# A change to a kernel

A Trainium2 kernel in raw Bass. Each change is traced through the code before it is run; then its result is given, and at the end why.

## The inputs

From the reference program:

~~~python
D_MODEL = 1024
BATCH = 1
SEQ = 256
DEPTH = 2
N_MIXERS = 2
N_MLSTM = (DEPTH + 1) // 2
N_HGRN = DEPTH // 2
CHUNK = 64
M_HEADS = 8
M_DV = D_MODEL // M_HEADS
M_DQK = M_DV // 2
M_QK = M_HEADS * M_DQK
M_V = M_HEADS * M_DV
M_PROJ = 2 * M_QK + 2 * M_V + 2 * M_HEADS
CONV_K = 4
IGATE_CAP = 15.0
HG_EXPAND = 128
HG_HEADS = D_MODEL // HG_EXPAND
HG_DK = HG_EXPAND
HG_DV = D_MODEL // HG_HEADS
HG_PROJ = 2 * HG_HEADS * HG_DK + 2 * D_MODEL
D_FF = 2816
N_EXPERTS = 8
TOP_K = 2
D_FF_EXPERT = D_FF // 2
EPS = 1e-6
NEG = -1e30
F_FLOOR = 1e-30
DEPTH_2 = 1
MEM_LEN = 256
MOBA_HEADS = 8
MOBA_HEAD_DIM = 64
MOBA_BLOCK = 256
MOBA_TOPK = 3
FOX_HEADS = 8
FOX_HEAD_DIM = 64
MEM_HEADS = 4
MEM_HEAD_DIM = 128
Q_BLOCK = 128
ROPE_THETA = 500000.0
ROPE_FRACTION_DIV = 4
N_BRANCHES = 3
D_FF_2 = ((-((-8 * D_MODEL) // 3)) + 255) // 256 * 256
NORM_EPS = 1e-6
MOBA_WIDTH = MOBA_HEADS * MOBA_HEAD_DIM
FOX_WIDTH = FOX_HEADS * FOX_HEAD_DIM
MEM_WIDTH = MEM_HEADS * MEM_HEAD_DIM
def setup_inputs(seed=0):
    out = dict(first_inputs(seed))
    for name, value in second_inputs(seed + 1).items():
        if name != "x":
            out[name + "_2"] = value
    return out
def setup_inputs(seed=0):
    import zlib
    import numpy as np
    out = dict(_drawn_inputs(seed))
    spreads = {}
    factors = {'norm1_w': 3.685,
     'norm2_w': 2.859,
     'm_i_bias': 8.0,
     'm_conv_b': 8.0,
     'm_norm_w': 6.537,
     'h_norm_w': 4.588,
     'g_q_moba_2': 4.199,
     'g_k_moba_2': 5.651,
     'g_q_fox_2': 4.697,
     'g_k_fox_2': 4.615,
     'g_q_mem_2': 8.0,
     'g_k_mem_2': 8.0,
     'g_mem_2': 5.847,
     'b_forget_2': 32.272}
    for name, (base, spread) in spreads.items():
        noise = np.random.default_rng([zlib.crc32(name.encode()), seed]).standard_normal(out[name].shape)
        drawn = base * np.exp(spread * noise) if base else spread * noise
        out[name] = jnp.asarray(drawn.astype(out[name].dtype))
    for name, factor in factors.items():
        out[name] = (out[name] * factor).astype(out[name].dtype)
    return out
~~~

## The kernel

This version passes the check below. Parts that the changes do not touch are left out, as marked.

~~~python
from contextlib import ExitStack
import numpy as np
import concourse.bass as bass
from concourse import mybir
SEQ, D = 256, 1024
KT = D // 128
TT = SEQ // 128
M_HEADS, M_DQK, M_DV = 8, 64, 128
M_QK, M_V = M_HEADS * M_DQK, M_HEADS * M_DV
H_HEADS, H_D = 8, 128
D_FF, N_EXPERTS = 2816, 8
D_GROUP = D_FF // 2
# ... lines 13 to 15 left out
F_FLOOR = 1e-30
BIG = 1e30
A_HEADS, A_D, C_HEADS, C_D = 8, 64, 4, 128
N_RAW, N_HL = 3, 3
# ... lines 20 to 26 stand in the diff
C_COLS = C_LEVEL + (LEVELS + 1) * 128
BRANCHES = ((0, A_HEADS, A_D, True, False), (A_HEADS, A_HEADS, A_D, True, True),
            (2 * A_HEADS, C_HEADS, C_D, False, False))
NORMED = ((0, 0, A_D, 0, 0, 0), (1, A_D, A_D, 0, 1, 1), (None, 4 * A_D + C_D, C_D, 2, 1, 2),
          (3, 2 * A_D, A_D, 1, 0, 3), (4, 3 * A_D, A_D, 1, 1, 4), (6, 4 * A_D, C_D, 2, 0, 6))
# ... lines 32 to 39 stand in the diff
HEAD_OF = tuple((b, h) for b, (_, n, _, _, _) in enumerate(BRANCHES) for h in range(n))
# ... lines 41 to 47 left out
ATT_UNITS = (gate_units(0) + gate_units(1) + gate_units(2)
# ... lines 49 to 58 left out
def starts_later(slot):
# ... lines 60 to 67 stand in the diff
M_SLOTS = ("a", "aw", "aw", "a", "aw", "a", "aw", "", "")
# ... lines 69 to 76 left out
def t_bank_s(gh):
# ... lines 78 to 83 stand in the diff
    row, col = np.arange(128)[:, None], np.arange(128)[None, :]
    c[:, C_CAUSAL:C_CAUSAL + 128] = np.where(col > row, -BIG, 0.0)
    c[:, C_CAUSALT:C_CAUSALT + 128] = np.where(row > col, BIG, 0.0)
    rot = A_D // 4
    half = rot // 2
# ... lines 89 to 99 left out
    for lev in range(LEVELS):
# ... lines 101 to 105 left out
def build(nc, t, out):
    fp, fr, bf, i32 = mybir.dt.float32, mybir.dt.float32r, mybir.dt.bfloat16, mybir.dt.int32
    ALU, ACT, AX = mybir.AluOpType, mybir.ActivationFunctionType, mybir.AxisListType
    ctx = ExitStack()
    with ctx:
# ... lines 111 to 113 left out
        def sem(name):
            return ctx.enter_context(nc.semaphore(name))
# ... lines 116 to 120 left out
        AH = sb("AH", [128, KT, SEQ], fr)
        AL = sb("AL", [128, KT, SEQ], fr)
        HH = sb("HH", [128, 12, SEQ], fr)
        HL = sb("HL", [128, 12, SEQ], fr)
        acc = sb("acc", [128, 3, UNIT])
        TS = sb("TS", [128, TT, D])
        GB = sb("GB", [128, 2, D])
        Z = sb("Z", [128, 10240])
        cst = sb("cst", [128, C_COLS])
# ... lines 130 to 132 left out
        vec = sb("vec", [128, 128])
# ... lines 134 to 140 left out
        ident = cst[:, C_ID:C_ID + 128]
        ps = ctx.enter_context(nc.psum_tensor("ps", [128, 8, 512], fp))
        ss, rs = col[:, 0:16], col[:, 16:32]
# ... lines 144 to 150 left out
        lbc = col[:, 120:136]
# ... lines 152 to 163 left out
        w_used = sem("w_used")
        ada_used = sem("ada_used")
        ada_sum, gate_in = sem("ada_sum"), sem("gate_in")
        ps_free = sem("ps_free")
# ... lines 168 to 174 left out
        sq_done = sem("sq_done")
# ... lines 176 to 192 stand in the diff
        e_silu, e_prod, e_tp, e_hidden = sem("e_silu"), sem("e_prod"), sem("e_tp"), sem("e_hidden")
# ... lines 194 to 205 left out
        og = tok(Z[:, 4352:6400])
# ... lines 207 to 209 left out
        hv = tok(Z[:, 2048:4096])
        at = Z[:, 6400:8448].rearrange("p (g n) -> p g n", g=16)
        ax = Z[:, 8448:9472].rearrange("p (h n) -> p h n", h=H_HEADS)
# ... lines 213 to 219 stand in the diff
        fwb = Z[:, 4096:5120]
        gate_bias = [[GB[:, 0, :], GB[:, 1, :]], [Z[:, 5120:6144], Z[:, 8448:9472]]]
# ... lines 222 to 242 left out
        h_in, h_out = wview(t["h_w_in"][0]), wview(t["h_w_out"][0])
# ... lines 244 to 280 left out
        E_COLS = [(512 * c, min(512, D_GROUP - 512 * c)) for c in range(3)]
        E_JOBS = [4 * E_COLS[j // 4][1] for j in range(12)] + JOBS[12:]
        LEAD = 2
        def at_least(eng, s, v):
            if not isinstance(v, int) or v > 0:
                eng.wait_ge(s, v)
        block = ctx.enter_context(nc.Block())
        @block.sync
        def _(sp):
# ... lines 290 to 297 left out
            def t_unit(w, wm, c0, n):
                slot = load(w, wm[:, 0:KT, c0:c0 + n], KT * n, lambda r: r.rearrange("p (k n) -> p k n", k=KT))
                u, _ = w.next_unit()
                w.free_at[slot] = (w_lo, u + 1)
            def m_unit(w, wm, k0, nk, c0, n=512):
                slot = load(w, wm[:, k0:k0 + nk, c0:c0 + n], nk * n, lambda r: r.rearrange("p (k n) -> p k n", k=nk))
                u, _ = w.next_unit()
                w.free_at[slot] = (w_lo, u + 1)
# ... lines 306 to 309 left out
            def m_matrix(w, wm, c0, chunks, kts=KT):
                for c in range(chunks):
                    for k0 in range(0, kts, 4):
                        m_unit(w, wm, k0, 4, c0 + 512 * c)
# ... lines 314 to 330 left out
            def half(w, names, e, side=lambda j: None):
                g, u, d = (t[n][0] for n in names)
                cut = slice(e * D_GROUP, (e + 1) * D_GROUP) if isinstance(e, int) else bass.ds(e * D_GROUP, D_GROUP)
# ... lines 334 to 336 left out
            units = [lambda c=c: t_unit(w, m_in, 256 * c, 256) for c in range(4)]
# ... lines 338 to 346 left out
            for unit in units[taken:]:
                unit()
# ... lines 349 to 358 stand in the diff
            sp.wait_ge(heads_done, 2)
# ... lines 360 to 387 left out
        @block.gpsimd
# ... lines 389 to 399 stand in the diff
            pool.wait_ge(x_ready, 6)
            pool.memset(Y, 0.0).then_inc(sum_clear, 1)
        @block.scalar
        def _(act):
            steps = [0]
            def link(ins):
                steps[0] += 1
                ins.then_inc(act_step, 1)
                act.wait_ge(act_step, steps[0])
            act.dma_start(cst[:, C_ID:C_ID + 128], t["shape_consts"][:, C_ID:C_ID + 128]).then_inc(cst_in, 16)
# ... lines 410 to 420 left out
            act.activation(cond[:, :], vec[:, V_C:V_C + 8], ACT.Silu).then_inc(cond_set, 1)
            act.dma_start(cst[:, C_ID + 128:], t["shape_consts"][:, C_ID + 128:]).then_inc(cst_in, 16)
            def hi(w, n=UNIT):
                s, full = w.next_raw()
                u, h = w.next_unit()
                act.wait_ge(raw_full[s], full)
                at_least(act, w_used, u - N_HL + 1)
                act.activation(whi[:, h, 0:n], raw_at[s][:, 0:n], ACT.Copy).then_inc(w_hi, 1)
            def his(w, k):
                for _ in range(k):
                    hi(w)
# ... lines 432 to 435 left out
            def root(n, c0=0):
                roots[0] += 1
                act.wait_ge(root_in, roots[0])
                act.activation(rs[:, c0:c0 + n], rs[:, c0:c0 + n], ACT.Sqrt).then_inc(root_out, 1)
# ... lines 440 to 458 left out
            def head_squares(i, h):
                return act.activation(flatA[:, 0:128], TS[:, i, 128 * h:128 * h + 128], ACT.Square,
                                      accum_out=ss[:, 8 * i + h:8 * i + h + 1])
# ... lines 462 to 587 left out
            for slot in range(M_HEADS + 1):
                if slot in (3, 7):
                    output_gate(slot // 4)
                if slot < M_HEADS:
# ... lines 592 to 596 left out
                    act.activation(em[:, h % 2, 256:384], ps[:, bank, 256:384], ACT.Exp, bias=gcol[:, 1, h:h + 1],
                                   scale=-1.0).then_inc(m_exp, 1)
# ... lines 599 to 620 left out
            for _ in range(LEAD):
                hi(w)
# ... lines 623 to 660 stand in the diff
            squares(X)
            second_half(scl, mod[:, 2, :], split=False)
            act.dma_start(fwb, t["final_norm_w"].rearrange("(o n) -> o n", o=1).to_broadcast([128, D])).then_inc(late_in, 16)
            act.wait_ge(g_vec, 3)
            act.activation(mm2[:, 3, :], mm2[:, 2, :], ACT.Exp).then_inc(g_act, 1)
# ... lines 666 to 670 left out
            def experts(tiles):
                base = steps[0]
# ... lines 673 to 683 left out
            act.wait_ge(mem_in, 16)
# ... lines 685 to 691 stand in the diff
            squares(X)
            his(w, 2)
            second_half(vec[:, V_GMIX:V_GMIX + 8])
            for j in range(7):
                his(w, 2)
                if j == 0:
                    act.wait_ge(g_vec, 4)
                    link(act.activation(frow[:, 2, :], frow[:, 1, :], ACT.Exp, scale=-1.0))
                    act.activation(frow[:, 2, :], frow[:, 2, :], ACT.Ln, bias=1.0).then_inc(g_act, 1)
                if j in NORM_BEHIND:
# ... lines 702 to 704 left out
                    src = mkv[:, 0] if NORMED[n][0] is None else qkv[:, NORMED[n][0]]
                    act.activation(tok(GB[:, 0, :]), src, ACT.Square).then_inc(sq_done, 1)
                    root(2 * (512 // NORMED[n][2]))
            first_unit = w.unit - LEAD
            def exponential(gh):
                _, _, dh, causal, _ = BRANCHES[HEAD_OF[gh][0]]
# ... lines 711 to 745 left out
        def _(pe):
            w = Walk()
            stage = [0]
            def pair(w):
                p, bank = w.next_pair()
                at_least(pe, ps_free, p - 3)
                return bank
# ... lines 753 to 757 left out
            def input_half(q):
# ... lines 759 to 765 stand in the diff
                wl = wlo[:, h, 0:KT * n].rearrange("p (k n) -> p k n", k=KT)
                for f in range(n // 128):
                    for k in range(KT):
                        if k % 4 == 0:
# ... lines 770 to 777 stand in the diff
                pe.wait_ge(w_lo, u + 1)
                wh = whi[:, h, 0:nk * n].rearrange("p (k n) -> p k n", k=nk)
                wl = wlo[:, h, 0:nk * n].rearrange("p (k n) -> p k n", k=nk)
                for i in range(tiles):
                    for k in range(nk):
                        kk = k0 + k
# ... lines 784 to 789 stand in the diff
                    bank = pair(w)
                    for k0 in range(0, kts, 4):
                        m_unit(w, bank, k0, 4, kts, sh, sl, s0)
            def keep_busy(w, n, bank=None):
                if bank is None:
                    at_least(pe, ps_free, w.pair - 3)
                    bank = 2 * w.pb
                for _ in range(n):
                    pe.matmul(ps[:, bank, 0:SEQ], ident, ones[:, :], start=True, stop=True)
            def transposes(w, before=0):
                stage[0] += 1
                keep_busy(w, before)
                pe.wait_ge(ts_ready, stage[0])
# ... lines 803 to 809 left out
            def new_input(whole=False):
                inputs[0] += 1
                if whole:
                    halves_in[0] = 2 * inputs[0]
                    pe.wait_ge(a_ready, halves_in[0])
# ... lines 815 to 1006 left out
            pe.wait_ge(ps_free, PAIR_HEADS)
# ... lines 1008 to 1022 left out
            ada_gates(w, (0, 1, 2))
# ... lines 1024 to 1065 stand in the diff
            bank = pair(w)
# ... lines 1067 to 1171 left out
            def stream_half(u, i):
# ... lines 1173 to 1183 left out
                sh, sl, s0, kts = (AH, AL, k0, KT) if kind == "g" else (HH, HL, 4 * b, 4)
# ... lines 1185 to 1188 left out
                if i == 1:
                    ins.then_inc(w_used, 1)
            for slot in range(ATT_SLOTS):
                halves = att_halves(slot)
# ... lines 1193 to 1201 left out
            for u in range(ATT_INSIDE, len(ATT_UNITS)):
                for i in range(TT):
                    stream_half(u, i)
            pe.wait_ge(ps_free, w.pair)
            keep_busy(w, 3)
            pe.wait_ge(ts_ready, 10)
            for q in range(2):
                bank = pair(w)
                for k in range(4):
                    for i in range(TT):
                        ins = pe.transpose(ps[:, bank + k // 2, SEQ * (k % 2) + 128 * i:SEQ * (k % 2) + 128 * (i + 1)],
                                           TS[:, i, 512 * q + 128 * k:512 * q + 128 * (k + 1)], ident)
                ins.then_inc(tp_done, 1)
            keep_busy(w, 3)
            new_input()
            m_matrix(w, 2)
            stage[0] = 10
            transposes(w, 15)
            keep_busy(w, 8)
            new_input(whole=True)
            assert w.pair == PAIR_FFN2 and w.pb == PAIR_FFN2 % 4
# ... lines 1223 to 1225 left out
        def _(dve):
            steps = [0]
            def link(ins):
                steps[0] = steps[0] + 1
                ins.then_inc(vec_step, 1)
                dve.wait_ge(vec_step, steps[0])
            def both(ins, s, n):
                ins.then_inc(s, 1)
                dve.wait_ge(s, n)
            def free(w, ins):
                w.next_pair()
                ins.then_inc(ps_free, 1)
                dve.wait_ge(ps_free, w.pair)
            def bank_of(w):
                return 2 * w.pb
            def lo(w, n=UNIT):
                s, _ = w.next_raw()
                u, h = w.next_unit()
                dve.wait_ge(w_hi, u + 1)
                dve.tensor_tensor(wlo[:, h, 0:n], raw_at[s][:, 0:n], whi[:, h, 0:n].bitcast(fp), ALU.subtract)\
                   .then_inc(w_lo, 1)
            def los(w, k):
                for _ in range(k):
                    lo(w)
# ... lines 1250 to 1260 left out
            def root(n, width, c0=0):
                m, y, s = ms[:, c0:c0 + n], rs[:, c0:c0 + n], nt[:, c0:c0 + n]
                link(dve.tensor_scalar(m, ss[:, c0:c0 + n], 1.0 / width, EPS, ALU.mult, ALU.add))
                dve.reciprocal(y, m).then_inc(root_in, 1)
                counts["root"] += 1
                dve.wait_ge(root_out, counts["root"])
                link(dve.tensor_tensor(s, y, y, ALU.mult))
                link(dve.tensor_tensor(s, s, m, ALU.mult))
                link(dve.tensor_scalar(s, s, -0.5, 1.5, ALU.mult, ALU.add))
                link(dve.tensor_tensor(y, y, s, ALU.mult))
# ... lines 1271 to 1279 left out
            def to_features(w, scale=None, shift=None, split=True, factor=1.0):
                for q in range(2):
# ... lines 1282 to 1308 left out
                    half_ = slice(4 * q, 4 * q + 4)
                    link(dve.tensor_copy(AH[:, half_, :], AF[:, half_, :]))
                    dve.tensor_tensor(AL[:, half_, :], AF[:, half_, :], AH[:, half_, :].bitcast(fp), ALU.subtract)\
                       .then_inc(a_ready, 1)
                    counts["a"] += 1
                if not split:
                    dve.sem_inc(a_ready, 2)
                    counts["a"] += 2
                dve.wait_ge(a_ready, counts["a"])
            def norm_scale(scale_cols, norm_cols):
                link(dve.scalar_tensor_tensor(scl, scale_cols, 1.0, norm_cols, ALU.add, ALU.mult))
            def head_norm(w, norm_cols):
                dve.wait_ge(ogs_set, 3)
                link(dve.tensor_tensor(og, TS[:, :, :], og, ALU.mult))
                counts["sq"] += 1
                dve.wait_ge(sq_done, counts["sq"])
                root(16, M_DV)
                counts["ts"] += 1
                dve.tensor_tensor(flatT.rearrange("p (g n) -> p g n", g=16),
# ... lines 1328 to 1341 stand in the diff
                    for i in range(TT):
                        ins = dve.tensor_tensor(tmp[:, i, :], ps[:, bank + i, :], GB[:, 0, cut], ALU.mult)
# ... lines 1344 to 1528 left out
            dve.sem_inc(heads_done, 1)
            gate_heads(1)
            counts["ts"] += 1
            norm_heads(1).then_inc(ts_ready, 1)
# ... lines 1533 to 1544 left out
            ffn_ada(0, 1)
# ... lines 1546 to 1551 stand in the diff
                    for i in range(TT):
# ... lines 1553 to 1558 left out
            ada_gates(w, 6, 1, (0, 1, 2))
# ... lines 1560 to 1659 stand in the diff
            dve.wait_ge(small_mm, 2)
            bank = bank_of(w)
# ... lines 1662 to 1673 left out
            dve.tensor_tensor(mm2[:, 2, :], mm2[:, 1, :], mm2[:, 0, :], ALU.subtract).then_inc(g_vec, 1)
# ... lines 1675 to 1977 left out
~~~

## The check

Each version is built for the chip and then run in the instruction-level simulator with its race detector on. The run must end, and the outputs must be finite and agree with the reference within bounds. A version can fail by a data race, a semaphore race, a deadlock, NaN or inf, wrong values, a read of memory that it has not written, or a refusal by the build. The simulator fills memory that was never written with NaN and refuses most reads of bytes that still belong to an earlier tile.

## Change 1, to the kernel above

~~~diff
--- before.py
+++ after.py
@@ -20,7 +20,6 @@
 N_RAW_E = 6
 UNIT = 2048
 LEVELS = 7
-LN_SHIFT = 2.0 ** 50
 V_NORM1, V_NORM2, V_C, V_CONVW, V_CONVB, V_MNORM, V_LB, V_HNORM, V_GMIX, V_GMEM, V_GFFN = \
     0, 16, 32, 40, 72, 80, 88, 96, 104, 112, 120
 C_ID, C_CAUSAL, C_CAUSALT, C_COS, C_SIN, C_FOX, C_RANK, C_LEVEL = 0, 128, 256, 384, 400, 416, 434, 448
@@ -32,8 +31,8 @@
 NORM_BEHIND = {entry[5]: n for n, entry in enumerate(NORMED)}
 PAIR_HEADS = 2 + 2 + 1 + 2 + 2 + 1 + 2 + 1
 PAIR_FFN = PAIR_HEADS + 2 + 2 + 2 + 2
-PAIR_LEVELS = PAIR_FFN + 16 + 4 + 2 + 4 + 4
-PAIR_MOE = PAIR_LEVELS + 2 * LEVELS + 3 + 2 + 2 + 2 + 2 + 1 + 1 + 2
+PAIR_LEVELS = PAIR_FFN + 16 + 4 + 2
+PAIR_MOE = PAIR_LEVELS + 2 + 2 + 1 + 1 + 2
 E_PAIRS = 16
 PAIR_ATT = PAIR_MOE + E_PAIRS * N_EXPERTS + 2 + 2 + 2 + 7 + 1 + 6
 PAIR_FFN2 = PAIR_ATT + 12 + 2 + 2 + 2
@@ -60,8 +59,8 @@
     return [u for n, (u, i) in enumerate(att_halves(slot)) if i == 0 and n]
 def att_bank(u):
     return 6 if u < ATT_INSIDE else (0, 2, 6)[(u - ATT_INSIDE) % 3]
-FEATURE_TPS = (2, 4, 6, 8, 10, 12, 14, 16, 24, 26)
-FEATURE_PAIRS = (3, PAIR_HEADS + 1, PAIR_FFN - 1, PAIR_FFN + 16 + 4 + 1, PAIR_LEVELS + 2 * LEVELS + 3 + 2 + 1,
+FEATURE_TPS = (2, 4, 6, 8, 10, 12, 14, 22, 24)
+FEATURE_PAIRS = (3, PAIR_HEADS + 1, PAIR_FFN - 1, PAIR_FFN + 16 + 4 + 1,
                  PAIR_MOE - 5, PAIR_MOE + E_PAIRS * N_EXPERTS + 1, PAIR_MOE + E_PAIRS * N_EXPERTS + 2 + 2 + 1,
                  PAIR_FFN2 - 5, PAIR_FFN2 - 1)
 M_BEFORE = "wwaawwwwwwawawaa"
@@ -78,6 +77,16 @@
     return 2 * (gh % 2)
 def t_bank_o(n):
     return 4 + n % 2
+H_PLAN = {(4, 1): ((0, 0),), (5, 0): ((0, 1),), (5, 1): ((0, 2),), (6, 0): ((0, 3),), (6, 1): ((0, 4),),
+          (7, 0): ((0, 5),), (7, 1): ((0, 6),), (8, 0): ((0, 7),), (8, 1): ((1, 0),), (9, 0): ((0, 8), (1, 1)),
+          (9, 1): ((1, 2),), (10, 0): ((1, 3), (0, "o")), (10, 1): ((1, 4),), (11, 0): ((1, 5),), (11, 1): ((1, 6),),
+          (12, 0): ((1, 7),), (12, 1): ((1, 8),), (13, 1): ((1, "o"),), (14, 1): ((0, "t"),), (16, 1): ((1, "t"),)}
+H_STEPS = tuple(step for at in sorted(H_PLAN) for step in H_PLAN[at])
+H_UPDATES = tuple(step for step in H_STEPS if step[1] in range(1, 9))
+def h_unit_bank(j):
+    return 2 * ((PAIR_LEVELS + j % 2) % 4)
+def h_step_bank(n):
+    return 2 * ((PAIR_LEVELS + 2 + n % 2) % 4)
 def shape_constants():
     c = np.zeros((128, C_COLS), np.float32)
     c[:, C_ID:C_ID + 128] = np.eye(128)
@@ -176,17 +185,17 @@
         ts_ready, tp_done, a_ready = sem("ts_ready"), sem("tp_done"), sem("a_ready")
         small_mm = sem("small_mm")
         g_vec, g_act = sem("g_vec"), sem("g_act")
-        conv_done, og_set, ogs_set, qk_silu = sem("conv_done"), sem("og_set"), sem("ogs_set"), sem("qk_silu")
+        conv_done, ogs_set, qk_silu = sem("conv_done"), sem("ogs_set"), sem("qk_silu")
         v_set = sem("v_set")
         col_tp, cols_set = sem("col_tp"), sem("cols_set")
         m_sc, m_exp, m_pt, m_o, heads_done = (sem("m_sc"), sem("m_exp"), sem("m_pt"), sem("m_o"), sem("heads_done"))
-        h_raw, h_act, h_vec = sem("h_raw"), sem("h_act"), sem("h_vec")
-        l_sub, l_exp, l_kq, l_mm = sem("l_sub"), sem("l_exp"), sem("l_kq"), sem("l_mm")
-        h_o = sem("h_o")
+        h_act, h_vec, f_set, u_free = sem("h_act"), sem("h_vec"), sem("f_set"), sem("u_free")
+        l_kq, l_mm, l_free = sem("l_kq"), sem("l_mm"), [sem("l_free0"), sem("l_free1")]
+        n_ts, n_high, h_ready = sem("n_ts"), sem("n_high"), sem("h_ready")
         mem_in, sum_clear = sem("mem_in"), sem("sum_clear")
         half_set, hn_half, mod_set = sem("half_set"), sem("hn_half"), sem("mod_set")
         head_out = sem("head_out")
-        starts_set, sums_set, at_clear = sem("starts_set"), sem("sums_set"), sem("at_clear")
+        at_clear = sem("at_clear")
         tokens_set, crowd_set = sem("tokens_set"), sem("crowd_set")
         pick_set, place_tp, place_set = sem("pick_set"), sem("place_tp"), sem("place_set")
         e_gather, e_high, e_in = sem("e_gather"), sem("e_high"), sem("e_in")
@@ -213,7 +222,12 @@
         flatA = AF[:, :, :].rearrange("p k t -> p (k t)")
         flatT = TS[:, :, :].rearrange("p i n -> p (i n)")
         hq, hk, hb = acc[:, 0, :], acc[:, 1, :], acc[:, 2, :]
-        level_buf = [flatA, flatT, Z[:, 0:2048]]
+        def h_decay(j, c):
+            if j == 0:
+                return flatA[:, 1024 * c:1024 * c + 1024]
+            n = 1024 >> j
+            base = 2048 - (4096 >> j)
+            return hb[:, base + c * n:base + (c + 1) * n]
         Y = tok(Z[:, 0:2048])
         sil = Z[:, 2048:3072].rearrange("p (b n) -> p b n", b=2)
         hid = Z[:, 3072:4096].rearrange("p (b n) -> p b n", b=2)
@@ -349,10 +363,12 @@
             for e in range(2):
                 half(w, ("ffn_w_gate", "ffn_w_up", "ffn_w_down"), e,
                      lambda j: ada_unit(w, 1, (12 * e + j) // 8, (12 * e + j) % 8))
-            for c in range(8):
+            for c in (4, 5, 0, 1, 6, 7, 2, 3):
                 t_unit(w, h_in, 256 * c, 256)
             m_matrix(w, h_in, 2 * D, 4)
-            m_matrix(w, h_out, 0, 2)
+            for k0 in (0, 4):
+                for c in range(2):
+                    m_unit(w, h_out, k0, 4, 512 * c)
             w.depth = N_RAW_E
             assert w.slot == 0
             expert(w, 0, 0, N_RAW)
@@ -389,11 +405,7 @@
         def _(pool):
             pool.memset(ones[:, :], 1.0).then_inc(ones_set, 1)
             pool.wait_ge(heads_done, 1)
-            pool.memset(at, 1.0).then_inc(starts_set, 1)
-            pool.wait_ge(starts_set, 1)
-            pool.memset(at[:, :, 0:1], 0.0).then_inc(starts_set, 1)
             pool.memset(Y, 0.0).then_inc(sum_clear, 1)
-            pool.wait_ge(sums_set, 1)
             pool.memset(at, 0.0).then_inc(at_clear, 1)
             pool.wait_ge(heads_done, 2)
             pool.memset(Y, 0.0).then_inc(sum_clear, 1)
@@ -623,38 +635,108 @@
                 skip_raw(w, 1)
             group(w, lambda j: skip_raw(w, 1), LEAD)
             his(w, LEAD)
+            act.wait_ge(h_vec, 1)
+            act.activation(lbc[:, 0:8], lbc[:, 0:8], ACT.Exp).then_inc(h_act, 1)
             act.wait_ge(x_ready, 2)
             squares(X)
             second_half(scl, mod[:, 0, :])
-            his(w, 6 - LEAD)
-            act.wait_ge(h_raw, 1)
-            act.activation(hq, hq, ACT.Silu)
-            his(w, 4)
-            act.wait_ge(h_raw, 2)
-            act.activation(flatA, hk, ACT.Sigmoid).then_inc(h_act, 1)
-            act.activation(hk, hk, ACT.Sigmoid, scale=-1.0).then_inc(h_act, 1)
-            act.wait_ge(h_vec, 1)
-            act.activation(lbc[:, 0:8], lbc[:, 0:8], ACT.Exp).then_inc(h_act, 1)
+            h_first = w.unit - LEAD
+            def h_unit_pair(j):
+                act.wait_ge(w_used, h_first + 2 * j + 2)
+                bank = h_unit_bank(j)
+                return ps[:, bank:bank + 2, :]
+            def forget_out(c):
+                src = h_unit_pair(2 * c)
+                cut = slice(1024 * c, 1024 * c + 1024)
+                act.activation(flatA[:, cut].rearrange("p (b n) -> p b n", b=2), src, ACT.Sigmoid)
+                act.activation(hk[:, cut].rearrange("p (b n) -> p b n", b=2), src, ACT.Sigmoid, scale=-1.0).then_inc(u_free, 1)
+                act.wait_ge(u_free, 2 * c + 1)
+                act.wait_ge(h_vec, 2)
+                for k in range(4 * c, 4 * c + 4):
+                    one = slice(SEQ * k, SEQ * k + SEQ)
+                    ins = act.activation(flatA[:, one], flatA[:, one], ACT.Identity, bias=lbc[:, k:k + 1],
+                                         scale=lbc[:, 8 + k:9 + k])
+                ins.then_inc(f_set, 1)
+                for k in range(4 * c, 4 * c + 4):
+                    one = slice(SEQ * k, SEQ * k + SEQ)
+                    act.activation(hk[:, one], hk[:, one], ACT.Identity, scale=lbc[:, 8 + k:9 + k])
+            def query_out(c):
+                src = h_unit_pair(2 * c + 1)
+                act.activation(hq[:, 1024 * c:1024 * c + 1024].rearrange("p (b n) -> p b n", b=2), src, ACT.Silu)\
+                   .then_inc(u_free, 1)
+            def value_out(c):
+                src = h_unit_pair(4 + c)
+                act.activation(hv[:, :, 512 * c:512 * c + 512], src, ACT.Copy).then_inc(u_free, 1)
+            def gate_out(c):
+                src = h_unit_pair(6 + c)
+                act.activation(og[:, :, 512 * c:512 * c + 512], src, ACT.Silu).then_inc(u_free, 1)
+            def level_out(c, s):
+                n, masked = H_STEPS.index((c, s)), H_STEPS.index((c, 5))
+                act.wait_ge(l_mm, n + 1)
+                bank = h_step_bank(n)
+                g0 = 8 * c
+                if s == 8:
+                    act.activation(ax[:, 4 * c:4 * c + 4, :], ps[:, bank, :].rearrange("p (h n) -> p h n", h=4), ACT.Copy)\
+                       .then_inc(l_free[n % 2], 1)
+                    return
+                act.wait_ge(l_free[masked % 2], masked // 2 + 1)
+                src = ps[:, bank:bank + 2, :].rearrange("p b (g n) -> p (b g) n", g=4)
+                if s == 7:
+                    ins = act.activation(at[0:64, g0:g0 + 8, 64:128], src[0:64, :, 64:128], ACT.Copy)
+                else:
+                    act.activation(at[0:32, g0:g0 + 8, 32:64], src[0:32, :, 32:64], ACT.Copy)
+                    ins = act.activation(at[64:96, g0:g0 + 8, 96:128], src[64:96, :, 96:128], ACT.Copy)
+                ins.then_inc(l_free[n % 2], 1)
+            def squares_of_half(c):
+                act.wait_ge(head_out, M_HEADS + c + 1)
+                for i in range(TT):
+                    for h in range(4):
+                        ins = act.activation(flatA[:, 0:128], TS[:, i, 512 * c + 128 * h:512 * c + 128 * h + 128], ACT.Square,
+                                             accum_out=ss[:, 8 * c + 4 * i + h:8 * c + 4 * i + h + 1])
+                        if (i, h) < (TT - 1, 3):
+                            link(ins)
+                ins.then_inc(sq_done, 1)
+            def normed_high(c):
+                n = H_STEPS.index((c, "t"))
+                act.wait_ge(l_mm, n + 1)
+                bank = h_step_bank(n)
+                for k in range(4):
+                    kk = 4 * c + k
+                    act.activation(HH[:, kk, :], ps[:, bank + k // 2, SEQ * (k % 2):SEQ * (k % 2) + SEQ], ACT.Identity,
+                                   scale=vec[:, V_HNORM + kk:V_HNORM + kk + 1]).then_inc(n_high, 1)
+            his(w, 3)
+            forget_out(0)
+            hi(w)
+            query_out(0)
+            his(w, 3)
+            forget_out(1)
+            hi(w)
+            query_out(1)
+            level_out(0, 6)
+            hi(w)
+            level_out(0, 7)
+            hi(w)
+            value_out(0)
+            level_out(0, 8)
             his(w, 2)
-            act.wait_ge(h_vec, 2)
-            act.activation(flatT, flatA, ACT.Ln)
-            act.activation(level_buf[2], flatA, ACT.Ln, scale=LN_SHIFT).then_inc(h_act, 1)
-            his(w, 4 + LEAD)
-            act.wait_ge(og_set, 1)
-            act.activation(og, og, ACT.Silu).then_inc(ogs_set, 1)
-            for lev in range(LEVELS + 1):
-                act.wait_ge(l_sub, lev + 1)
-                act.activation(level_buf[lev % 3], level_buf[lev % 3], ACT.Exp).then_inc(l_exp, 1)
-            for i in range(TT):
-                act.wait_ge(head_out, M_HEADS + i + 1)
-                for h in range(H_HEADS):
-                    ins = head_squares(i, h)
-                    if (i, h) < (TT - 1, H_HEADS - 1):
-                        link(ins)
-            ins.then_inc(sq_done, 1)
-            root(16)
-            second_half(vec[:, V_HNORM:V_HNORM + 8])
-            his(w, 4 - LEAD)
+            value_out(1)
+            squares_of_half(0)
+            level_out(1, 6)
+            hi(w)
+            root(8)
+            level_out(1, 7)
+            hi(w)
+            level_out(1, 8)
+            gate_out(0)
+            hi(w)
+            squares_of_half(1)
+            normed_high(0)
+            hi(w)
+            root(8, 8)
+            gate_out(1)
+            hi(w)
+            normed_high(1)
+            hi(w)
             w.depth = N_RAW_E
             his(w, LEAD)
             act.wait_ge(x_ready, 3)
@@ -685,7 +767,7 @@
             squares(memx)
             second_half(vec[:, V_GMEM:V_GMEM + 8])
             his(w, 2)
-            act.wait_ge(a_ready, 2 * 7)
+            act.wait_ge(a_ready, 2 * 6)
             act.wait_ge(x_ready, 4)
             squares(X)
             act.wait_ge(x_ready, 5)
@@ -759,7 +841,7 @@
                 if halves_in[0] < 2 * inputs[0] and q == halves_in[0] % 2:
                     halves_in[0] += 1
                     pe.wait_ge(a_ready, halves_in[0])
-            def t_unit(w, bank, n=256):
+            def t_unit(w, bank, n=256, between=lambda: None):
                 u, h = w.next_unit()
                 pe.wait_ge(w_lo, u + 1)
                 wh = whi[:, h, 0:KT * n].rearrange("p (k n) -> p k n", k=KT)
@@ -770,8 +852,10 @@
                             input_half(k // 4)
                         ins = three(ps[:, bank, SEQ * f:SEQ * (f + 1)], wh[:, k, 128 * f:128 * (f + 1)],
                                     wl[:, k, 128 * f:128 * (f + 1)], AH[:, k, :], AL[:, k, :], k == 0, k == KT - 1)
+                    if f == 0:
+                        between()
                 ins.then_inc(w_used, 1)
-            def m_unit(w, bank, k0, nk, kts, sh=AH, sl=AL, s0=0, n=512, tiles=TT):
+            def m_unit(w, bank, k0, nk, kts, sh=AH, sl=AL, s0=0, n=512, tiles=TT, between=lambda: None):
                 u, h = w.next_unit()
                 if sh is AH:
                     input_half(k0 // 4)
@@ -784,6 +868,8 @@
                         ins = three(ps[:, bank + i, 0:n], sh[:, s0 + kk, 128 * i:128 * (i + 1)],
                                     sl[:, s0 + kk, 128 * i:128 * (i + 1)], wh[:, k, :], wl[:, k, :],
                                     kk == 0, kk == kts - 1)
+                    if i == 0:
+                        between()
                 ins.then_inc(w_used, 1)
             def m_matrix(w, chunks, kts=KT, sh=AH, sl=AL, s0=0):
                 for _ in range(chunks):
@@ -1024,42 +1110,77 @@
             transposes(w, 8)
             keep_busy(w, 4)
             new_input()
-            for _ in range(4):
-                bank = pair(w)
-                t_unit(w, bank)
-                t_unit(w, bank + 1)
-            m_matrix(w, 4)
-            for lev in range(-1, LEVELS + 1):
-                n = lev + 1
-                if lev < LEVELS:
-                    pe.wait_ge(l_kq, n + 1)
-                    lhs = rhs = level_buf[n % 3].rearrange("p (g t) -> p g t", g=16)
+            assert w.pair == PAIR_LEVELS
+            group_of = [a.rearrange("p (g t) -> p g t", g=16) for a in (hk, hq)]
+            def level_product(c, s):
+                n = H_STEPS.index((c, s))
+                bank = h_step_bank(n)
+                keys, queries = group_of
+                pe.wait_ge(l_free[n % 2], n // 2)
+                if s == 0:
+                    pe.wait_ge(u_free, 2 + 2 * c)
                 else:
-                    lhs, rhs = (a.rearrange("p (g t) -> p g t", g=16) for a in (hk, hq))
-                for half_ in range(1 if lev < 0 else 2):
-                    bank = pair(w)
-                    for g in range(8):
-                        if lev < 0:
-                            l_ap, r_ap = lhs[:, 2 * g, :], rhs[:, 2 * g + 1, :]
-                        else:
-                            l_ap, r_ap = lhs[:, 8 * half_ + g, :], rhs[:, 8 * half_ + g, :]
-                        ins = pe.matmul(ps[:, bank + g // 4, 128 * (g % 4):128 * (g % 4) + 128], l_ap, r_ap,
-                                        start=True, stop=True)
-                    ins.then_inc(l_mm, 1)
-            for i in range(TT):
-                bank = pair(w)
-                if i == 0:
-                    pe.wait_ge(ps_free, w.pair - 1)
-                for h in range(H_HEADS):
-                    o = ps[:, bank + h // 4, 128 * (h % 4):128 * (h % 4) + 128]
-                    ins = pe.matmul(o, at[:, 2 * h + i, :], hv[:, i, 128 * h:128 * h + 128], start=True, stop=i == 0)
-                    if i:
-                        ins = pe.matmul(o, ax[:, h, :], hv[:, 0, 128 * h:128 * h + 128], start=False, stop=True)
-                ins.then_inc(h_o, 1)
-            transposes(w, 20)
-            keep_busy(w, 4)
-            new_input()
-            m_matrix(w, 2)
+                    pe.wait_ge(l_kq, H_UPDATES.index((c, s)) + 1)
+                for g in range(4 if s == 8 else 8):
+                    if s == 8:
+                        k, q, o = keys[:, 8 * c + 2 * g, :], queries[:, 8 * c + 2 * g + 1, :], ps[:, bank, 128 * g:128 * g + 128]
+                    else:
+                        k, q = keys[:, 8 * c + g, :], queries[:, 8 * c + g, :]
+                        o = ps[:, bank + g // 4, 128 * (g % 4):128 * (g % 4) + 128]
+                    ins = pe.matmul(o, k, q, start=True, stop=True)
+                ins.then_inc(l_mm, 1)
+            def value_product(c):
+                n, last = H_STEPS.index((c, "o")), H_STEPS.index((c, 8))
+                bank = h_step_bank(n)
+                pe.wait_ge(l_free[n % 2], n // 2)
+                pe.wait_ge(l_free[last % 2], last // 2 + 1)
+                pe.wait_ge(l_free[(last + 1) % 2], (last + 1) // 2)
+                pe.wait_ge(u_free, 5 + c)
+                for i in range(TT):
+                    for h in range(4 * c, 4 * c + 4):
+                        o = ps[:, bank + i, 128 * (h % 4):128 * (h % 4) + 128]
+                        ins = pe.matmul(o, at[:, 2 * h + i, :], hv[:, i, 128 * h:128 * h + 128], start=True, stop=i == 0)
+                        if i:
+                            ins = pe.matmul(o, ax[:, h, :], hv[:, 0, 128 * h:128 * h + 128], start=False, stop=True)
+                ins.then_inc(l_mm, 1)
+            def normed_transposes(c):
+                n = H_STEPS.index((c, "t"))
+                bank = h_step_bank(n)
+                pe.wait_ge(l_free[n % 2], n // 2)
+                pe.wait_ge(n_ts, c + 1)
+                for k in range(4):
+                    for i in range(TT):
+                        ins = pe.transpose(ps[:, bank + k // 2, SEQ * (k % 2) + 128 * i:SEQ * (k % 2) + 128 * (i + 1)],
+                                           TS[:, i, 512 * c + 128 * k:512 * c + 128 * (k + 1)], ident)
+                ins.then_inc(l_mm, 1)
+            def h_steps(u, end):
+                for c, s in H_PLAN.get((u, end), ()):
+                    if s == "o":
+                        value_product(c)
+                    elif s == "t":
+                        normed_transposes(c)
+                    else:
+                        level_product(c, s)
+            for u in range(16):
+                j = u // 2
+                if u % 2 == 0:
+                    pe.wait_ge(ps_free, PAIR_LEVELS - 3 + min(j, 1))
+                    at_least(pe, u_free, j - 1)
+                if u == 4:
+                    pe.wait_ge(ps_free, PAIR_LEVELS)
+                if u < 8:
+                    t_unit(w, h_unit_bank(j) + u % 2, between=lambda: h_steps(u, 0))
+                else:
+                    m_unit(w, h_unit_bank(j), 4 * (u % 2), 4, KT, between=lambda: h_steps(u, 0))
+                h_steps(u, 1)
+            out_banks = pair(w), pair(w)
+            for k0 in (0, 4):
+                pe.wait_ge(h_ready, 1 + k0 // 4)
+                for c in range(2):
+                    if k0 == 0:
+                        pe.wait_ge(u_free, 7 + c)
+                    m_unit(w, out_banks[c], k0, 4, KT, HH, HL)
+                    h_steps(16 + 2 * (k0 // 4) + c, 1)
             transposes(w, 16)
             keep_busy(w, 4)
             new_input(whole=True)
@@ -1328,14 +1449,14 @@
                                   Z[:, 4352:6400].rearrange("p (g n) -> p g n", g=16),
                                   rs.rearrange("p (g o) -> p g o", o=1).to_broadcast([128, 16, 128]), ALU.mult)\
                    .then_inc(ts_ready, 1)
-            def out_matrix(w, n_ready, ahead):
-                first = w.unit - LEAD
+            def out_matrix(w, n_ready, ahead, units=(2, 4), ready=0):
+                first = w.unit - LEAD - ready
                 for c in range(2):
                     if c == 0:
-                        los(w, 2)
+                        los(w, 2 - ready)
                     else:
                         ahead()
-                    dve.wait_ge(w_used, first + 2 * c + 2)
+                    dve.wait_ge(w_used, first + units[c])
                     bank = bank_of(w)
                     cut = slice(512 * c, 512 * c + 512)
                     tmp = tok(flatA[:, 1024 * c:1024 * c + 1024])
@@ -1546,6 +1667,8 @@
             to_features(w, scl, mod[:, 2, :])
             link(dve.tensor_copy(gcur, ones2))
             dve.wait_ge(sum_clear, 1)
+            dve.tensor_tensor(lbc[:, 0:8], vec[:, V_LB:V_LB + 8], vec[:, V_LB:V_LB + 8], ALU.subtract)\
+               .then_inc(h_vec, 1)
             w = groups(w, 2, side=ffn_ada)
             def add_layer(n_ready, gate_row=None, s=x_ready):
                 if gate_row is not None:
@@ -1560,100 +1683,143 @@
             norm_scale(mod[:, 1, :], vec[:, V_NORM1 + 8:V_NORM1 + 16])
             normalise(X)
             to_features(w, scl, mod[:, 0, :])
-            dve.tensor_tensor(lbc[:, 0:8], vec[:, V_LB:V_LB + 8], vec[:, V_LB:V_LB + 8], ALU.subtract)\
-               .then_inc(h_vec, 1)
-            first_unit = w.unit - LEAD
-            for q in range(4):
-                los(w, 2)
-                dve.wait_ge(w_used, first_unit + 2 * q + 2)
-                bank = bank_of(w)
-                dst = (hq if q < 2 else hk)[:, 1024 * (q % 2):1024 * (q % 2) + 1024]
-                free(w, dve.tensor_copy(dst.rearrange("p (b n) -> p b n", b=2), ps[:, bank:bank + 2, :]))
-                if q % 2:
-                    dve.sem_inc(h_raw, 1)
-            for c in range(4):
-                los(w, 2)
-                dve.wait_ge(w_used, first_unit + 8 + 2 * c + 2)
-                bank = bank_of(w)
-                dst = (hv if c < 2 else og)[:, :, 512 * (c % 2):512 * (c % 2) + 512]
-                free(w, dve.tensor_copy(dst, ps[:, bank:bank + 2, :]))
-                if c == 0:
-                    dve.wait_ge(h_act, 3)
-                    link(dve.reciprocal(lbc[:, 8:16], lbc[:, 0:8]))
-                    link(dve.tensor_tensor(lbc[:, 0:8], lbc[:, 0:8], lbc[:, 8:16], ALU.mult))
-                    link(dve.tensor_tensor(lbc[:, 0:8], lbc[:, 0:8], lbc[:, 0:8], ALU.subtract))
-                    link(dve.tensor_scalar(lbc[:, 8:16], lbc[:, 0:8], -1.0, 1.0, ALU.mult, ALU.add))
-                    for k in range(KT):
-                        cut = slice(SEQ * k, SEQ * (k + 1))
-                        dve.tensor_scalar(hk[:, cut], hk[:, cut], lbc[:, 8 + k:9 + k], None, ALU.mult)
-                        ins = dve.tensor_scalar(flatA[:, cut], flatA[:, cut], lbc[:, 8 + k:9 + k], lbc[:, k:k + 1],
-                                                ALU.mult, ALU.add)
-                    link(ins)
-                    both(dve.tensor_scalar(flatA, flatA, F_FLOOR, None, ALU.max), h_vec, 2)
-                if c == 1:
-                    dve.wait_ge(h_act, 4)
-                    kq = level_buf[2]
-                    dve.tensor_scalar(flatA, flatA, 2.0 ** -40, None, ALU.is_lt)
-                    link(dve.tensor_scalar(kq, kq, float(np.log(LN_SHIFT)), None, ALU.subtract))
-                    link(dve.copy_predicated(flatT, flatA.bitcast(i32), kq))
-                    dve.wait_ge(starts_set, 2)
-                    both(dve.tensor_tensor_scan(hb, at.rearrange("p g n -> p (g n)"), flatT, 0.0, ALU.mult, ALU.add),
-                         sums_set, 1)
-            dve.sem_inc(og_set, 1)
-            def halves(a, blk):
-                v = a.rearrange("p (n two b) -> p n two b", two=2, b=blk)
-                return v[:, :, 0, :], v[:, :, 1, :]
-            def sub(n):
-                blk = 128 >> n
-                left, right = halves(level_buf[n % 3], blk)
-                bl, br = halves(hb, blk)
-                ref = bl[:, :, blk - 1:blk].to_broadcast([128, 1024 // blk, blk])
-                dve.tensor_tensor(left, ref, bl, ALU.subtract)
-                if n == 0:
-                    dve.tensor_copy(right, br).then_inc(l_sub, 1)
+            dve.wait_ge(h_act, 1)
+            link(dve.reciprocal(lbc[:, 8:16], lbc[:, 0:8]))
+            link(dve.tensor_tensor(lbc[:, 0:8], lbc[:, 0:8], lbc[:, 8:16], ALU.mult))
+            link(dve.tensor_tensor(lbc[:, 0:8], lbc[:, 0:8], lbc[:, 0:8], ALU.subtract))
+            both(dve.tensor_scalar(lbc[:, 8:16], lbc[:, 0:8], -1.0, 1.0, ALU.mult, ALU.add), h_vec, 2)
+            def decays(c):
+                dve.wait_ge(f_set, c + 1)
+                link(dve.tensor_scalar(h_decay(0, c), h_decay(0, c), F_FLOOR, None, ALU.max))
+                for j in range(6):
+                    two = h_decay(j, c).rearrange("p (n two) -> p n two", two=2)
+                    link(dve.tensor_tensor(h_decay(j + 1, c), two[:, :, 0], two[:, :, 1], ALU.mult))
+            def level_update(c, s):
+                before = H_STEPS.index((c, s - 1))
+                dve.wait_ge(l_mm, before + 1)
+                cut = slice(1024 * c, 1024 * c + 1024)
+                if s == 1:
+                    dve.tensor_tensor(hq[:, cut], hq[:, cut], h_decay(0, c), ALU.mult).then_inc(l_kq, 1)
+                    return
+                b = 1 << (s - 2)
+                decay = h_decay(s - 2, c)
+                if s < 8:
+                    n = 512 // b
+                    keys, queries = (a[:, cut].rearrange("p (n two b) -> p n two b", two=2, b=b) for a in (hk, hq))
+                    d = decay.rearrange("p (n two) -> p n two", two=2)
+                    left, right = keys[:, :, 0, :], queries[:, :, 1, :]
+                    over_left, over_right = d[:, :, 0:1], d[:, :, 1:2]
                 else:
-                    dve.tensor_tensor(right, br, ref, ALU.subtract).then_inc(l_sub, 1)
-            mm_count = 0
-            sub(0)
-            for n in range(LEVELS + 2):
-                if n < LEVELS:
-                    sub(n + 1)
-                if n <= LEVELS:
-                    dve.wait_ge(l_exp, n + 1)
-                    blk = 128 >> n
-                    left, right = halves(level_buf[n % 3], blk)
-                    dve.tensor_tensor(left, left, halves(hk, blk)[0], ALU.mult)
-                    dve.tensor_tensor(right, right, halves(hq, blk)[1], ALU.mult).then_inc(l_kq, 1)
-                for m in ([n - 1] if n <= LEVELS else [n - 1, n]):
-                    if m < 0:
-                        continue
-                    for half_ in range(1 if m == 0 else 2):
-                        mm_count += 1
-                        dve.wait_ge(l_mm, mm_count)
-                        bank = bank_of(w)
-                        src = ps[:, bank:bank + 2, :]
-                        if m == 0:
-                            ins = dve.tensor_copy(ax.rearrange("p (b h) n -> p b (h n)", b=2), src)
-                        else:
-                            c0 = C_LEVEL + 128 * (m - 1)
-                            dve.wait_ge(at_clear, 1)
-                            mask = cst[:, c0:c0 + 128].bitcast(i32).rearrange("p (o n) -> p o n", o=1)\
-                                .to_broadcast([128, 8, 128])
-                            ins = dve.copy_predicated(at[:, 8 * half_:8 * half_ + 8, :], mask,
-                                                      src.rearrange("p b (g n) -> p (b g) n", g=4))
-                        free(w, ins)
-            for i in range(TT):
-                dve.wait_ge(h_o, i + 1)
-                bank = bank_of(w)
-                free(w, dve.tensor_copy(TS[:, i, :].rearrange("p (b n) -> p b n", b=2), ps[:, bank:bank + 2, :]))
-                dve.sem_inc(head_out, 1)
+                    n = 4
+                    keys, queries = (a[:, cut].rearrange("p (h f b) -> p h f b", f=4, b=b) for a in (hk, hq))
+                    d = decay.rearrange("p (h f) -> p h f", f=4)
+                    left, right = keys[:, :, 0, :], queries[:, :, 3, :]
+                    over_left, over_right = d[:, :, 2:3], d[:, :, 1:2]
+                dve.tensor_tensor(left, left, over_right.to_broadcast([128, n, b]), ALU.mult)
+                dve.tensor_tensor(right, right, over_left.to_broadcast([128, n, b]), ALU.mult).then_inc(l_kq, 1)
+            def level_mask(c, s):
+                n = H_STEPS.index((c, s))
+                if s:
+                    before = H_STEPS.index((c, s - 1))
+                    dve.wait_ge(l_free[before % 2], before // 2 + 1)
+                dve.wait_ge(l_mm, n + 1)
+                bank = h_step_bank(n)
+                c0 = C_LEVEL + 128 * (LEVELS - s)
+                mask = cst[:, c0:c0 + 128].bitcast(i32).rearrange("p (o n) -> p o n", o=1).to_broadcast([128, 8, 128])
+                dve.copy_predicated(at[:, 8 * c:8 * c + 8, :], mask,
+                                    ps[:, bank:bank + 2, :].rearrange("p b (g n) -> p (b g) n", g=4))\
+                   .then_inc(l_free[n % 2], 1)
+            def heads_out(c):
+                n = H_STEPS.index((c, "o"))
+                dve.wait_ge(l_mm, n + 1)
+                bank = h_step_bank(n)
+                dve.tensor_copy(TS[:, :, 512 * c:512 * c + 512], ps[:, bank:bank + 2, :]).then_inc(head_out, 1)
+                dve.wait_ge(head_out, M_HEADS + c + 1)
+                dve.sem_inc(l_free[n % 2], 1)
+            def heads_norm(c):
+                counts["sq"] += 1
+                dve.wait_ge(sq_done, counts["sq"])
+                root(8, M_DV, 8 * c)
+                for i in range(TT):
+                    half = TS[:, i, 512 * c:512 * c + 512].rearrange("p (h n) -> p h n", h=4)
+                    ins = dve.tensor_tensor(half, half, rs[:, 8 * c + 4 * i:8 * c + 4 * i + 4]
+                                            .rearrange("p (h o) -> p h o", o=1).to_broadcast([128, 4, 128]), ALU.mult)
+                link(ins)
+            def heads_gate(c):
+                dve.wait_ge(u_free, 7 + c)
+                cut = slice(512 * c, 512 * c + 512)
+                dve.tensor_tensor(TS[:, :, cut], TS[:, :, cut], og[:, :, cut], ALU.mult).then_inc(n_ts, 1)
+            def normed_low(c):
+                n = H_STEPS.index((c, "t"))
+                bank = h_step_bank(n)
+                for k in range(4):
+                    kk = 4 * c + k
+                    dve.wait_ge(n_high, 4 * c + 2 * (k // 2) + 2)
+                    ins = dve.scalar_tensor_tensor(HL[:, kk, :], ps[:, bank + k // 2, SEQ * (k % 2):SEQ * (k % 2) + SEQ],
+                                                   vec[:, V_HNORM + kk:V_HNORM + kk + 1], HH[:, kk, :].bitcast(fp),
+                                                   ALU.mult, ALU.subtract)
+                ins.then_inc(h_ready, 1)
+                dve.wait_ge(h_ready, c + 1)
+                dve.sem_inc(l_free[n % 2], 1)
+            los(w, 4)
+            decays(0)
+            dve.wait_ge(at_clear, 1)
+            lo(w)
+            level_update(0, 1)
+            level_mask(0, 0)
+            level_update(0, 2)
+            level_mask(0, 1)
+            lo(w)
+            level_update(0, 3)
+            level_mask(0, 2)
+            level_update(0, 4)
+            level_mask(0, 3)
+            lo(w)
+            level_update(0, 5)
+            level_mask(0, 4)
+            decays(1)
+            level_update(0, 6)
+            level_mask(0, 5)
+            lo(w)
+            level_update(0, 7)
+            level_update(0, 8)
+            lo(w)
+            level_update(1, 1)
+            level_mask(1, 0)
+            level_update(1, 2)
+            level_mask(1, 1)
+            lo(w)
+            level_update(1, 3)
+            level_mask(1, 2)
+            level_update(1, 4)
+            level_mask(1, 3)
+            heads_out(0)
+            lo(w)
+            level_update(1, 5)
+            level_mask(1, 4)
+            level_update(1, 6)
+            level_mask(1, 5)
+            lo(w)
+            level_update(1, 7)
+            level_update(1, 8)
+            heads_norm(0)
+            lo(w)
+            lo(w)
+            heads_out(1)
             dve.sem_inc(heads_done, 1)
-            head_norm(w, V_HNORM)
-            to_features(w, vec[:, V_HNORM:V_HNORM + 8])
+            heads_gate(0)
+            lo(w)
+            normed_low(0)
+            heads_norm(1)
+            lo(w)
+            heads_gate(1)
+            lo(w)
+            normed_low(1)
+            lo(w)
             def expert_start():
                 w.depth = N_RAW_E
                 los(w, LEAD)
-            out_matrix(w, 3, expert_start)
+            out_matrix(w, 3, expert_start, units=(3, 4), ready=2)
             norm_scale(mod[:, 3, :], vec[:, V_NORM2 + 8:V_NORM2 + 16])
             normalise(X)
             to_features(w, scl, mod[:, 2, :], split=False)
~~~

### Trace

1. Hunks in order.
- Constants: `LN_SHIFT` goes; `PAIR_LEVELS` and `PAIR_MOE` shrink; `FEATURE_TPS` and `FEATURE_PAIRS` lose one entry; `H_PLAN`, `H_STEPS` and bank functions arrive.
- Semaphores: `og_set`, `h_raw`, `l_sub`, `l_exp`, `h_o`, `starts_set`, `sums_set` go; `f_set`, `u_free`, `l_free`, `n_ts`, `n_high`, `h_ready` come.
- `h_decay` views of `flatA` and `hb` replace `level_buf`.
- Sync: `h_in` column order and `h_out` order change.
- Pool: the starts memsets go; `at` is cleared right after `Y`.
- ScalarE: new evacuations, level outputs, half norms; the `a_ready` wait becomes 2*6.
- TensorE: `between` hooks; the HGRN section is rewritten; one `transposes` and one `new_input` go.
- VectorE: `out_matrix` parameters; the log-sum scheme becomes running products; `head_norm` and one `to_features` go.

2. Pair counts and banks. PAIR_HEADS = 13, PAIR_FFN = 21, PAIR_LEVELS = 43. Unit banks: 43 % 4 = 3 gives 6-7, 44 % 4 = 0 gives 0-1. Step banks: 45 % 4 gives 2-3, 46 % 4 gives 4-5. These are disjoint. The out matrix takes pairs 43 and 44, the next transposes 45 and 46, then 1+1+2 reach 51 = PAIR_MOE, and PAIR_MOE-5 = 46 is the right feature pair.

3. First use of those banks. Unit 0 waits `ps_free` 40 (pair 39 gone from bank 6), j=1 waits 41, and `if u == 4` waits 43 before step (0,0) touches bank 2. Ordered.

4. Column order (4,5,0,1,6,7,2,3): j=0 is forget half 0, j=1 query half 0, j=2 forget half 1, j=3 query half 1. `u_free` reaches 1,2,3,4 in that order, then 5,6 for values and 7,8 for gates. The j=2 unit waits `u_free` 1, j=7 waits 6: the evacuation two back each time. The last pair, out matrix c=1, waits 8. Closed by `pe.wait_ge(u_free, 7 + c)`.

5. Arithmetic. `h_decay(1,0)` is hb 0:512, `h_decay(1,1)` 512:1024, `h_decay(2,0)` 1024:1280, `h_decay(6,1)` 2000:2016: no overlap. s=1 multiplies every query by its own f; s=2 (b=1) folds the odd f into even keys and the even f into odd queries; s=7 has b=32 and 16 pairs; s=8 takes quarter 0 keys by d[1] and quarter 3 queries by d[2]. That gives decay to the block's end and from its start. Mask `LEVELS - s` gives block 1 at s=1 and the diagonal at s=0, matching the old numbering m-1. No wrong value found.

6. Step order. Indices: (0,0)=0 … (0,7)=7, (1,0)=8, (0,8)=9, (1,1)=10, (1,2)=11, (1,3)=12, (0,o)=13, (1,4)=14, … (1,8)=18, (1,o)=19, (0,t)=20, (1,t)=21. VectorE issues updates (0,1)..(0,8), (1,1)..(1,8), the order of `H_UPDATES`. Could an update overwrite keys still being read? It waits `l_mm` of the preceding step of its half. For n=13, `l_free[1]` ≥ 6 covers step 11; last=9 gives both parities ≥ 5, so every `at` and `ax` write of half 0 has landed.

7. ScalarE writes to `at`: partitions 0:64, 0:32, 64:96, after the s=5 mask, itself behind `dve.wait_ge(at_clear, 1)`. Legal and ordered. The scratch write to `flatA[:, 0:128]` in `squares_of_half(0)` waits `head_out` 9, after VectorE's reads of that decay.

8. Liveness around unit 5. Its `between` needs update (0,1), which follows VectorE's lo of unit 6, which needs ScalarE's hi of unit 6, waiting `w_used` 4. Units 0-3 are done by then. The last hi before `forget_out(1)` is unit 8, waiting `w_used` 6, met when unit 5 ends. No cycle there.

9. Other counters of the removed blocks. `tp_done` loses 2, and `FEATURE_TPS` now runs ...14, 22, 24. `a_ready` loses one input, and the wait became 2*6. `h_act` is now 1 and VectorE waits 1. `sq_done` gets two half increments with `counts["sq"]` raised twice. These follow.

10. `ts_ready`. The removed call `head_norm(w, V_HNORM)` did `counts["ts"] += 1` and `.then_inc(ts_ready, 1)` once. Its replacement increments `n_ts` instead; no hunk adds a `ts_ready` increment. TensorE's removed `transposes(w, 20)` did `stage[0] += 1`, so later calls that count through `stage` shift by one. Does any wait use a literal? Yes, after the attention units: `pe.wait_ge(ts_ready, 10)`, and then `stage[0] = 10` with `transposes(w, 15)`, which waits 11. Neither line is in a hunk.

11. Were those literals exact before? Some `ts_ready` increments are in lines left out, so the total cannot be listed one by one. It is bounded by use, though: 11 guards the last normalised TS before the second feed-forward, and a looser count would let the transposes read TS while VectorE still writes it, since nothing else printed orders the two. Likewise 10 guards the attention output. The passing version therefore has the attention output as increment 10 and the following norm as 11. A tally would agree: ten feature stages, with one more increment if the mLSTM heads are signalled by halves, both on `ts_ready`; the lines that would show it are left out.

12. After the change the attention output is increment 9. TensorE stands at `pe.wait_ge(ts_ready, 10)` and issues neither its two sets of transposes nor their `tp_done`. VectorE needs those (entry with 22) to split the features, then the out matrix, the residual sum and the next norm, which would be increment 10. That lies behind TensorE's own wait, so each waits on the other for ever.

13. Remaining place: `keep_busy` before `transposes(w, 16)` writes bank 2, where step 20 lived. The out units with k0=0 wait `h_ready` 1, after `normed_low(0)`, so the bank is free. What sync loads after `heads_done` 2 is left out and cannot be judged.

14. Weighing: the new HGRN section holds up in order and arithmetic as far as printed. The stale literal is certain on every schedule if the old counts were exact, and no earlier fault was found. The forecast is a hang at TensorE's `ts_ready` wait of 10 in the attention output stage.

Verdict before the run: it deadlocks (chance of passing: 8 in 100).

### Result

The version deadlocked.

~~~text
DeadlockException: Deadlock detected!
simulate(): machine quiescent with 17 timeline(s) still parked — deadlock:
  core 0 I-10748: parked on SemWait { wait: SyncWait { sync_type: semaphore, id: 131, ant_name: Some("tp_done"), wait_mode: sem_ge_imm, wait_value: Some(21), wait_reg: None }, receive_overhead_ns: 7 }
  core 0 I-1857: parked on SemWait { wait: SyncWait { sync_type: semaphore, id: 131, ant_name: Some("tp_done"), wait_mode: sem_ge_imm, wait_value: Some(22), wait_reg: None }, receive_overhead_ns: 8 }
[cut]
~~~

## Trying a fix

Steps 10 to 12 found this. The printed waits for `tp_done` 21 and 22 fit the attention output's pair of increments under `FEATURE_TPS` entry 22; the message names no engine and is cut. Both `ts_ready` literals must drop by one, keeping `n_ts` separate.

~~~diff
--- before.py
+++ after.py
@@ -1326,5 +1326,5 @@
             pe.wait_ge(ps_free, w.pair)
             keep_busy(w, 3)
-            pe.wait_ge(ts_ready, 10)
+            pe.wait_ge(ts_ready, 9)
             for q in range(2):
                 bank = pair(w)
@@ -1337,5 +1337,5 @@
             new_input()
             m_matrix(w, 2)
-            stage[0] = 10
+            stage[0] = 9
             transposes(w, 15)
             keep_busy(w, 8)
~~~

The attention output should be increment 9, so TensorE can issue the transposes behind `tp_done` 21 and 22; `transposes(w, 15)` then waits 10 for the next norm. A wrong base count would let TensorE read `TS` early, but the stall at exactly this stage supports a shift of one. The main risk is a later fault or an absolute count in a left-out line. A pass is likely. Chance of passing: 77 in 100.

The patched version passed the check.

The pass confirms that `ts_ready` reaches 9 and 10 where TensorE now waits, and that the simulator finds no race or wrong value on its input; the patched version was not run on a chip. The patch cures the fault and gives up no overlap and no part of the change. The two literals were lowered together, so no run tested either alone. The printed lines show no further place to mend.

## Why change 1 failed

The rule comes from the code: a wait on a running count must not exceed the increments that can be issued before it passes. In the kernel before the change, the increment inside `head_norm` made the literal 10 exact.

`stage[0]` needs the same shift: left alone, it would make `transposes(w, 15)` wait for one increment more than VectorE can issue before that wait passes.

A chip would hang too: the Trainium skill's page on debugging hangs lists unsatisfiable semaphore waits as a cause.

The trace in hindsight. The forecast was right. Steps 10 to 12 decided it, and they hold: the lost `ts_ready` increment, the stale literals, then the circle through `tp_done`.

Recounted: pairs 13, 21, 43 and 51; step indices 13, 20 and 21; `u_free` 1 to 8; `l_free` 6 and 5; bank 2 for step 20.

Step 11 rested partly on left-out lines. Its tally, "with one more increment if the mLSTM heads are signalled by halves", was a guess about where the extra increment arises. The patched version's pass with 9 supports the total, though not that account of its origin. It leaves the new HGRN section as it is, so the doubts closed in steps 3 to 8 and 13 raised no objection in that simulator run.

To carry over. When a change removes a stage that increments a running semaphore, search the unchanged code for literal waits and counter resets on that semaphore further down, such as `pe.wait_ge(ts_ready, 10)` and `stage[0] = 10`, and lower them by the net number of increments removed ahead of them.
